# A change to a kernel

A Trainium2 kernel in raw Bass. Each change is traced through the code before it is run; then its result is given, and at the end why.

## The inputs

From the reference program:

~~~python
D_MODEL = 1024
BATCH = 1
SEQ = 1024
DEPTH = 2
N_MIXERS = 2
N_LRU_LAYERS = (DEPTH + N_MIXERS - 1) // N_MIXERS
N_RWKV_LAYERS = DEPTH // N_MIXERS
D_RNN = 1280
LRU_BLOCKS = 10
LRU_BLOCK = D_RNN // LRU_BLOCKS
CONV_WIDTH = 4
LRU_C = 8.0
LRU_MIN_RAD = 0.9
LRU_MAX_RAD = 0.999
RW_HEAD = 64
RW_HEADS = D_MODEL // RW_HEAD
LORA_DECAY = 64
LORA_AAA = 64
LORA_MV = 32
LORA_GATE = 160
N_SHIFT_MIX = 6
RW_GN_EPS = 64e-5
D_FF = ((8 * D_MODEL // 3 + 255) // 256) * 256
D_PLE = 256
RMS_EPS = 1e-6
_first_inputs = first_inputs
_narrow_inputs = first_inputs
DEPTH_2 = 1
D_MIX = D_MODEL
D_SSM = D_MIX // 2
D_ATTN = D_MIX // 2
SSM_GROUP_CH = 16
SSM_GROUPS = D_SSM // SSM_GROUP_CH
SSM_STATE = 64
HEAD_DIM = 64
N_HEADS = D_ATTN // HEAD_DIM
KV_HEADS = 2
Q_PER_KV = N_HEADS // KV_HEADS
WINDOW = 128
BLOCK = 128
EPS = 1e-6
SPLIT_SIZES = (D_SSM, D_SSM, N_HEADS * HEAD_DIM, KV_HEADS * HEAD_DIM, KV_HEADS * HEAD_DIM, D_ATTN)
D_IN = sum(SPLIT_SIZES)
def setup_inputs(seed=0):
    out = dict(first_inputs(seed))
    for name, value in second_inputs(seed + 1).items():
        if name != "x":
            out[name + "_2"] = value
    return out
def setup_inputs(seed=0):
    import zlib
    import numpy as np
    out = dict(_drawn_inputs(seed))
    spreads = {}
    factors = {'ssm_b_glu_2': 8.0, 'attn_sinks_2': 3.68, 'pl_b_gate_2': 8.0}
    for name, (base, spread) in spreads.items():
        noise = np.random.default_rng([zlib.crc32(name.encode()), seed]).standard_normal(out[name].shape)
        drawn = base * np.exp(spread * noise) if base else spread * noise
        out[name] = jnp.asarray(drawn.astype(out[name].dtype))
    for name, factor in factors.items():
        out[name] = (out[name] * factor).astype(out[name].dtype)
    return out
~~~

## The kernel

This version passes the check below. Parts that the changes do not touch are left out, as marked.

~~~python
from contextlib import ExitStack
import concourse.bass as bass
import numpy as np
from concourse import mybir
F32 = mybir.dt.float32
F32R = mybir.dt.float32r
BF16 = mybir.dt.bfloat16
ACT = mybir.ActivationFunctionType
ALU = mybir.AluOpType
AXX = mybir.AxisListType.X
P = 128
T = 1024
# ... lines 13 to 260 left out
def last_blocks_dve(dve, nc, g, sq, rows, add, before=0):
# ... lines 262 to 284 left out
def sum_square(dve, nc, g, q, s, sq, before=0):
# ... lines 286 to 326 left out
        nxt = ctx.enter_context(nc.sbuf_tensor("rw_next", [P, 10, T], F32))
# ... lines 328 to 615 left out
    m.ffn_rows.after = KR
# ... lines 617 to 643 left out
    m.ffn_rows.after = KD
# ... lines 645 to 688 left out
    nxt.after = KD + 2
# ... lines 690 to 1603 left out
def rw_core(nc, g, nxt, small):
    with ExitStack() as ctx:
# ... lines 1606 to 1660 left out
        with nc.Block(no_gpsimd_drain=True) as block:
# ... lines 1662 to 1731 left out
            def _(pe):
# ... lines 1733 to 1744 left out
                def variance(m):
                    pe.wait_ge(g.dev_ready.sem, g.dev_ready.base + m + 1)
                    head_sum(dev, STEP_BANK, g.var_done)
# ... lines 1748 to 1797 left out
                def inverses(m, lev, h):
                    pe.wait_ge(g.x_ready.sem, g.x_ready.base + 2 * LEV * m + 2 * lev + h + 1)
                    if lev == 0:
                        pe.wait_ge(g.ar_ready.sem, g.ar_ready.base + 2 * m + 2)
                    for j in range(NT):
                        for rows in heads:
                            last = nc.tensor.matmul(block_bank(D_BANK + h)[rows, j, :], X[rows, h, j, :], D[rows, h, j, :], start=True, stop=True)
                    last.then_inc(g.d_done.sem, 1)
                def last_corrections(m, h):
                    pe.wait_ge(g.dt_ready.sem, g.dt_ready.base + 2 * LEV * m + 2 * (LAST - 1) + h + 1)
                    for j in range(NT):
                        for rows, below in ((quarters[0], quarters[1]), (quarters[2], quarters[3])):
                            last = nc.tensor.matmul(block_bank(X_BANK + h)[rows, j, :], Nlow[below, h, j, :], DTc[below, h, j, :], start=True, stop=True)
                    last.then_inc(g.x_done.sem, 1)
                def last_inverses(m, h):
                    pe.wait_ge(g.x_ready.sem, g.x_ready.base + 2 * LEV * m + 2 * LAST + h + 1)
                    for j in range(NT):
                        for rows in (quarters[0], quarters[2]):
                            last = nc.tensor.matmul(block_bank(D_BANK + h)[rows, j, :], D[rows, h, j, :], X[rows, h, j, 0:BLK], start=True, stop=True)
                    last.then_inc(g.d_done.sem, 1)
                def solutions(m):
                    for h, b in ((0, X_BANK), (1, D_BANK)):
                        pe.wait_ge(g.dt_ready.sem, g.dt_ready.base + 2 * LEV * (m + 1))
                        pe.wait_ge(g.w_ready.sem, g.w_ready.base + 2 * m + 2)
                        for j in range(NT):
                            for rows in heads:
                                last = nc.tensor.matmul(two_wide(rows, b, j), DT[rows, h, j, :], tok[rows, j, A_:W_ + 1, heads[h]], start=True, stop=True)
                        last.then_inc(g.ug_done.sem, 1)
                def over_tiles(b, done, *terms):
                    for j in range(NT):
                        for n, (lhs, rhs) in enumerate(terms):
                            for cc, rows in enumerate(heads):
                                for h, hd in enumerate(heads):
                                    last = nc.tensor.matmul(bank(b + cc)[hd, j, :], lhs(rows, h, j), rhs(rows, h, j),
                                                            start=n == 0, stop=n == len(terms) - 1)
                    last.then_inc(done.sem, 1)
                def outputs(m, prior, following):
                    kept = lambda kind: lambda rows, h, j: tok[rows, j, kind, heads[h]]
                    w = lambda rows, h, j: GU[rows, h, j, HD:P]
                    rk = lambda rows, h, j: AR[rows, h, j, CH:2 * CH]
                    pe.wait_ge(g.ug_ready.sem, g.ug_ready.base + 2 * m + 2)
                    if prior:
                        pe.wait_ge(g.weighted.sem, g.weighted.base + m)
                    for j in range(NT):
                        for cc, rows in enumerate(heads):
                            for h, hd in enumerate(heads):
                                last = nc.tensor.matmul(two_wide(hd, STEP_BANK + 2 * cc, j), GU[rows, h, j, 0:HD], tok[rows, j, B_:RB_ + 1:RB_ - B_, hd],
                                                        start=True, stop=True)
                    last.then_inc(g.out_hm.sem, 1)
                    over_tiles(X_BANK, g.out_y, (kept(V_), rk), (w, kept(RB_)))
                    if following:
                        pe.wait_ge(g.bonus_ready.sem, g.bonus_ready.base + m + 2)
                    over_tiles(SUM_BANK, g.out_z, (kept(B_), w), (kept(K_), kept(V_)))
                pe.wait_ge(g.mask_loaded.sem, g.mask_loaded.base + 16)
                for m in range(KD):
                    prior, following = m > 0, m + 1 < KD
                    pe.wait_ge(g.hat_go.sem, g.hat_go.base + m + 1)
                    if prior:
                        pe.wait_ge(g.y1_ready.sem, g.y1_ready.base + m)
                    gram(X_BANK, at, bt, g.gram_n)
                    if not prior:
                        pe.wait_ge(g.bonus_ready.sem, g.bonus_ready.base + 1)
                    pe.wait_ge(g.hat_ready.sem, g.hat_ready.base + m + 1)
                    for j in range(NT):
                        transposes(m, j)
                        if prior and j:
                            step(m - 1, j if j < 4 else j + 1)
                        if j == 3:
                            pe.wait_ge(g.prep_ready.sem, g.prep_ready.base + m + 1)
                            pe.wait_ge(g.n_ready.sem, g.n_ready.base + m + 1)
                            gram(X_BANK, bt, rt, g.gram_rb)
                            if prior:
                                step(m - 1, 4)
                    gram_ar(m)
                    if prior:
                        step(m - 1, 9)
                    pe.wait_ge(g.rb_ready.sem, g.rb_ready.base + m + 1)
                    for h in (0, 1):
                        corrections(m, 0, h)
                        if prior:
                            step(m - 1, 10 + h)
                    first_solution(m)
                    for h in (0, 1):
                        inverses(m, 0, h)
                        if prior:
                            step(m - 1, 12 + h)
                    for h in (0, 1):
# ... lines 1885 to 1899 stand in the diff
                        corrections(m, 3, h)
                    for h in (0, 1):
                        inverses(m, 3, h)
                    for h in (0, 1):
                        last_corrections(m, h)
                    for h in (0, 1):
                        last_inverses(m, h)
                    if prior:
                        pe.wait_ge(g.y_ready.sem, g.y_ready.base + m)
                    solutions(m)
                    if following:
                        bonus_sum(m + 1)
                    outputs(m, prior, following)
                pe.wait_ge(g.y1_ready.sem, g.y1_ready.base + KD)
                pe.wait_ge(g.mt_ready.sem, g.mt_ready.base + KD)
                for cc in range(1, NC):
                    step(KD - 1, cc)
                variance(KD - 1)
            @block.scalar
            def _(act):
                def key_copy(m):
                    act.wait_ge(g.rw_loaded.sem, g.rw_loaded.base + 48 * (m + 1))
                    nc.scalar.activation(kk, kx, ACT.Copy, scale=col(g, "k_k", m))
                def key_square(m):
                    if m:
                        act.wait_ge(g.tr_done.sem, g.tr_done.base + NT * m)
                    nc.scalar.activation(t1, kx, ACT.Square, scale=col(g, "k_k", m)).then_inc(g.kksq_ready.sem, 1)
                def decay(m):
                    act.wait_ge(g.scanned.sem, g.scanned.base + m + 1)
                    nc.scalar.activation(e1, c, ACT.Exp, scale=DECAY)
                def growth(m):
                    nc.scalar.activation(e2, c, ACT.Exp, scale=-DECAY).then_inc(g.risen.sem, 1)
                def blend(m):
                    act.wait_ge(g.risen.sem, g.risen.base + m + 1)
                    act.wait_ge(g.cum_ready.sem, g.cum_ready.base + m + 1)
                    nc.scalar.activation(bv, a, ACT.Identity, scale=col(g, "k_a", m), bias=k_rest[:, m:m + 1]).then_inc(g.blend_ready.sem, 1)
                def decay_until(m):
                    act.wait_ge(g.cum_ready.sem, g.cum_ready.base + m + 1)
                    nc.scalar.activation(sw, sw, ACT.Exp, scale=DECAY).then_inc(g.exp_ready.sem, 1)
                key_rates, deviation_rates = (g.ps[:, b:b + 2, :] for b in (SUM_BANK, STEP_BANK))
                def log_key(m):
                    act.wait_ge(g.kksum_done.sem, g.kksum_done.base + m + 1)
                    nc.scalar.activation(key_rates, key_rates, ACT.Ln, scale=float(HD), bias=tiny).then_inc(g.kklog_ready.sem, 1)
                def inverse_key(m):
                    act.wait_ge(g.kklog_ready.sem, g.kklog_ready.base + m + 1)
                    nc.scalar.activation(key_rates, key_rates, ACT.Exp, scale=-0.5).then_inc(g.kkinv_ready.sem, 1)
                def log_variance(m):
                    act.wait_ge(g.var_done.sem, g.var_done.base + m + 1)
                    nc.scalar.activation(deviation_rates, deviation_rates, ACT.Ln, bias=norm_eps).then_inc(g.log_ready.sem, 1)
                def inverse_deviation(m):
                    act.wait_ge(g.log_ready.sem, g.log_ready.base + m + 1)
                    nc.scalar.activation(deviation_rates, deviation_rates, ACT.Exp, scale=-0.5).then_inc(g.gn_ready.sem, 1)
                def squares(m):
                    act.wait_ge(g.y_ready.sem, g.y_ready.base + m + 1)
                    nc.scalar.activation(dev, y2, ACT.Square).then_inc(g.dev_ready.sem, 1)
                def keep_tokens(m, j):
                    act.wait_ge(g.tr_done.sem, g.tr_done.base + NT * m + j + 1)
                    nc.scalar.activation(tok[:, j, 0:4, :], g.ps[:, TR_BANK[j], :].rearrange("p (u s) -> p u s", u=4), ACT.Copy).then_inc(g.tr_read.sem, 1)
                def keep_correction(m, lev, h):
                    act.wait_ge(g.x_done.sem, g.x_done.base + 2 * LEV * m + 2 * lev + h + 1)
                    ins = nc.scalar.activation(X[:, h, :, 0:BLK], block_bank(X_BANK + h), ACT.Copy, scale=upper)
                    if lev < LAST:
                        ins = nc.scalar.activation(X[:, h, :, BLK:CH], block_bank(X_BANK + h), ACT.Copy, scale=lower)
                    ins.then_inc(g.x_ready.sem, 1)
                for m in range(KD):
                    prior, following = m > 0, m + 1 < KD
                    act.wait_ge(g.gram_n.sem, g.gram_n.base + m + 1)
                    nc.scalar.activation(both_of(Nlow), both(X_BANK)[:, :, 0:BLK], ACT.Copy)
                    nc.scalar.activation(both_of(Nc), both(X_BANK)[:, :, BLK:CH], ACT.Copy, scale=lower).then_inc(g.n_ready.sem, 1)
                    for j in range(NT):
                        keep_tokens(m, j)
                    keep_correction(m, 0, 0)
                    keep_correction(m, 0, 1)
                    for h, hd in enumerate(heads):
                        act.wait_ge(g.w1_done.sem, g.w1_done.base + 2 * m + h + 1)
                        nc.scalar.activation(tok[:, :, W_, hd], bank(SUM_BANK + h), ACT.Copy).then_inc(g.w_ready.sem, 1)
                    if following:
                        key_copy(m + 1)
                        decay(m + 1)
                    keep_correction(m, 1, 0)
                    if following:
                        key_square(m + 1)
                    keep_correction(m, 1, 1)
                    if following:
# ... lines 1984 to 1998 stand in the diff
                    keep_correction(m, LAST, 0)
                    if following:
                        decay_until(m + 1)
                    keep_correction(m, LAST, 1)
                    if prior:
                        inverse_deviation(m - 1)
                    for h, b in ((0, X_BANK), (1, D_BANK)):
                        act.wait_ge(g.ug_done.sem, g.ug_done.base + 2 * m + h + 1)
                        nc.scalar.activation(GU[:, h], g.ps[:, b:b + 2, :].rearrange("p b (j s) -> p (b j) s", j=4), ACT.Copy).then_inc(g.ug_ready.sem, 1)
                    act.wait_ge(g.out_y.sem, g.out_y.base + m + 1)
                    nc.scalar.activation(paired_chunks(y1), pair(X_BANK), ACT.Copy).then_inc(g.y1_ready.sem, 1)
                    if prior:
                        act.wait_ge(g.normed.sem, g.normed.base + m)
                    act.wait_ge(g.out_z.sem, g.out_z.base + m + 1)
                    nc.scalar.activation(paired_chunks(dev), pair(SUM_BANK), ACT.Copy).then_inc(g.z_ready.sem, 1)
                squares(KD - 1)
                log_variance(KD - 1)
                inverse_deviation(KD - 1)
            @block.vector
            def _(dve):
                link = lambda ins: ch.link(dve, ins)
                def decay_sum(m, part):
                    quarter = slice(part * T // 4, (part + 1) * T // 4)
                    if part == 0:
                        dve.wait_ge(g.rw_loaded.sem, g.rw_loaded.base + 48 * (m + 1))
                    ins = nc.vector.tensor_tensor_scan(c[:, quarter], reset[:, quarter], sw[:, quarter], 0.0, ALU.mult, ALU.add)
                    if part == 3:
                        ins.then_inc(g.scanned.sem, 1)
                def decay_before(m, part):
                    half = slice(part * HALF, (part + 1) * HALF)
                    if part == 0:
                        dve.wait_ge(g.scanned.sem, g.scanned.base + m + 1)
                    ins = nc.vector.tensor_tensor(sw[:, half], c[:, half], sw[:, half], ALU.subtract)
                    if part:
                        ins.then_inc(g.cum_ready.sem, 1)
                def unit_key(m):
                    dve.wait_ge(g.kkinv_ready.sem, g.kkinv_ready.base + m + 1)
                    nc.vector.scalar_tensor_tensor(halves(kk), g.ps[:, SUM_BANK:SUM_BANK + 2, :], 1e12, halves(kk), ALU.min, ALU.mult).then_inc(g.unit_ready.sem, 1)
                def key_rate(m):
                    dve.wait_ge(g.blend_ready.sem, g.blend_ready.base + m + 1)
                    nc.vector.tensor_tensor(kx, kx, bv, ALU.mult).then_inc(g.key_ready.sem, 1)
                def receiver_key(m):
                    dve.wait_ge(g.key_ready.sem, g.key_ready.base + m + 1)
                    dve.wait_ge(g.rv_loaded.sem, g.rv_loaded.base + 32 * (m + 1))
                    nc.vector.scalar_tensor_tensor(bv, r, col(g, "r_k", m), kx, ALU.mult, ALU.mult).then_inc(g.rk_ready.sem, 1)
                def unit_rate(m):
                    dve.wait_ge(g.unit_ready.sem, g.unit_ready.base + m + 1)
                    link(nc.vector.tensor_tensor(a, a, kk, ALU.mult))
                def bonus_read(m):
                    dve.wait_ge(g.rksum_done.sem, g.rksum_done.base + m + 1)
                    if m > 1:
                        dve.wait_ge(g.normed.sem, g.normed.base + m - 1)
                    b = SUM_BANK if m else D_BANK
                    nc.vector.scalar_tensor_tensor(halves(bonus[m % 2]), g.ps[:, b:b + 2, :], float(HD), halves(v), ALU.mult, ALU.mult).then_inc(g.bonus_ready.sem, 1)
                def scaled(m):
                    dve.wait_ge(g.exp_ready.sem, g.exp_ready.base + m + 1)
                    nc.vector.scalar_tensor_tensor(at, kk, -1.0, sw, ALU.mult, ALU.mult)
                    nc.vector.tensor_tensor(bt, a, e2, ALU.mult)
                    nc.vector.tensor_tensor(kt, kx, e2, ALU.mult).then_inc(g.hat_go.sem, 1)
                def receiver(m):
                    nc.vector.tensor_tensor(rt, r, e1, ALU.mult).then_inc(g.prep_ready.sem, 1)
                def first_state(m):
                    dve.wait_ge(g.z_ready.sem, g.z_ready.base + m + 1)
                    nc.vector.tensor_copy(st[:, 1, :], z[:, 0, :]).then_inc(g.st_ready.sem, 1)
                def first_y(m):
                    if m:
                        dve.wait_ge(g.att_ready.sem, g.att_ready.base + m)
                    nc.vector.tensor_copy(y2[:, 0:CH], y1[:, 0:CH])
                def state(m, cc):
                    now_c = slice(cc * CH, (cc + 1) * CH)
                    dve.wait_ge(g.st_done.sem, g.st_done.base + m * (NC - 1) + cc)
                    if cc < NC - 1:
                        nc.vector.tensor_tensor(st[:, (cc + 1) % 2, :], step_bank(cc)[:, 0:CH], z[:, cc, :], ALU.add).then_inc(g.st_ready.sem, 1)
                    ins = nc.vector.tensor_tensor(y2[:, now_c], step_bank(cc)[:, CH:2 * CH], y1[:, now_c], ALU.add)
                    if cc == NC - 1:
                        ins.then_inc(g.y_ready.sem, 1)
                def group_norm(m):
                    dve.wait_ge(g.gn_ready.sem, g.gn_ready.base + m + 1)
                    nc.vector.scalar_tensor_tensor(halves(y2), halves(y2), col(g, "ln_w", m), g.ps[:, STEP_BANK:STEP_BANK + 2, :], ALU.mult, ALU.mult).then_inc(g.weighted.sem, 1)
                def group_bias(m):
# ... lines 2079 to 2085 left out
                    link(nc.vector.tensor_tensor(both_of(D), both_of(Nc), mask_block(0), ALU.mult))
                def first_eye(m):
                    link(nc.vector.tensor_tensor(both_of(D), both_of(D), mask_block(1), ALU.add))
                def first_transpose(m):
                    nc.vector.transpose(inv[:, 1, :], inv[:, 0, :]).then_inc(g.d0_ready.sem, 1)
                def masked_rb(m):
                    dve.wait_ge(g.gram_rb.sem, g.gram_rb.base + m + 1)
                    nc.vector.tensor_tensor(tok[:, :, RB_, :].rearrange("p j (h s) -> p h j s", h=2), pair(X_BANK),
                                            narrow("inclT").rearrange("p (a o) s -> p a o s", a=1).broadcast_to([P, 2, NT, CH]), ALU.mult).then_inc(g.rb_ready.sem, 1)
                def masked_ar(m, h):
                    dve.wait_ge(g.gram_ar.sem, g.gram_ar.base + m + 1)
                    src = g.ps[:, AR_BANK[h]:AR_BANK[h] + 2, :].rearrange("p a b -> p (a b)").rearrange("p (j x) -> p j x", j=NT)
                    nc.vector.tensor_tensor(AR[:, h], src, masks_ar, ALU.mult).then_inc(g.ar_ready.sem, 1)
                def grow(m, lev, h):
                    part = slice(h * HALF // 2, (h + 1) * HALF // 2)
                    dve.wait_ge(g.d_done.sem, g.d_done.base + 2 * LEV * m + 2 * lev + h + 1)
                    nc.vector.tensor_tensor(D[:, h], block_bank(D_BANK + h), D[:, h], ALU.add).then_inc(g.d_ready.sem, 1)
                    dve.wait_ge(g.d_ready.sem, g.d_ready.base + 2 * (LEV - 1) * m + 2 * lev + h + 1)
                    nc.vector.transpose(inv[:, 1, part], inv[:, 0, part]).then_inc(g.dt_ready.sem, 1)
                def whole(m, h):
                    dve.wait_ge(g.d_done.sem, g.d_done.base + 2 * LEV * m + 2 * LAST + h + 1)
                    dve.wait_ge(g.blocks_ready.sem, g.blocks_ready.base + 2 * m + h + 1)
                    nc.vector.scalar_tensor_tensor(DT[:, h, :, BLK:CH], block_bank(D_BANK + h), upper, DT[:, h, :, BLK:CH], ALU.mult, ALU.add).then_inc(g.dt_ready.sem, 1)
                scaled(0)
                bonus_read(0)
                receiver(0)
                dve.wait_ge(g.mask_loaded.sem, g.mask_loaded.base + 16)
                for m in range(KD):
                    prior, following = m > 0, m + 1 < KD
                    if prior:
                        first_state(m - 1)
                        first_y(m - 1)
                        state(m - 1, 1)
                    compact(m)
                    if prior:
                        state(m - 1, 2)
                    first_pairs(m)
                    if prior:
                        state(m - 1, 3)
                    first_eye(m)
                    if prior:
                        state(m - 1, 4)
                    first_transpose(m)
                    if prior:
                        state(m - 1, 5)
                    masked_rb(m)
                    if prior:
                        state(m - 1, 6)
                    if following:
                        decay_sum(m + 1, 0)
                    if prior:
                        state(m - 1, 7)
                    if following:
                        decay_sum(m + 1, 1)
                    if prior:
                        state(m - 1, 8)
                    if following:
                        decay_sum(m + 1, 2)
                        decay_sum(m + 1, 3)
                    masked_ar(m, 0)
                    if prior:
                        state(m - 1, 9)
                    masked_ar(m, 1)
                    if prior:
                        state(m - 1, 10)
                    if following:
                        decay_before(m + 1, 0)
                    if prior:
                        state(m - 1, 11)
                    if following:
                        decay_before(m + 1, 1)
                    grow(m, 0, 0)
                    if prior:
                        state(m - 1, 12)
                    grow(m, 0, 1)
                    if prior:
                        state(m - 1, 13)
                        state(m - 1, 14)
                        state(m - 1, 15)
                    grow(m, 1, 0)
# ... lines 2166 to 2174 stand in the diff
                    whole(m, 0)
                    whole(m, 1)
                    if prior:
# ... lines 2178 to 2184 stand in the diff
                    if following:
                        bonus_read(m + 1)
                    dve.wait_ge(g.out_hm.sem, g.out_hm.base + m + 1)
                    nc.vector.tensor_tensor(paired_chunks(ht), hm[:, :, :, CH:2 * CH], paired_chunks(rt), ALU.add).then_inc(g.ht_ready.sem, 1)
                    dve.wait_ge(g.rate_ready.sem, g.rate_ready.base + m + 1)
                    nc.vector.tensor_tensor(paired_chunks(end[:, 5, :]), hm[:, :, :, 0:CH], paired_chunks(end[:, 5, :]), ALU.add).then_inc(g.mt_ready.sem, 1)
                    if following:
                        dve.wait_ge(g.ht_ready.sem, g.ht_ready.base + m + 1)
                        receiver(m + 1)
                first_state(KD - 1)
                first_y(KD - 1)
                for cc in range(1, NC):
                    state(KD - 1, cc)
                group_norm(KD - 1)
                group_bias(KD - 1)
        for s, n in RW_COUNTS:
            g.signals[s].base += n
RW_COUNTS = ([(s, KD) for s in ("cum_ready risen exp_ready blend_ready kksq_ready kksum_done kkinv_ready rk_ready rksum_done prep_ready "
                                "kklog_ready log_ready hat_go hat_ready bonus_ready weighted normed y_ready dev_ready var_done gn_ready att_ready "
                                "gram_n gram_rb gram_ar rb_ready out_hm out_y out_z ht_ready mt_ready "
                                "y1_ready z_ready rate_ready scanned key_ready unit_ready n_ready nc_ready d0_ready").split()]
             + [(s, 2 * KD) for s in "w1_done w_ready ug_done ug_ready blocks_ready ar_ready".split()]
             + [(s, 10 * KD) for s in "x_done x_ready d_done dt_ready".split()]
             + [("d_ready", 8 * KD), ("off_ready", 8 * KD), ("tr_done", NT * KD), ("tr_read", NT * KD), ("st_ready", (NC - 1) * KD), ("st_done", (NC - 1) * KD),
                ("mask_loaded", 16), ("rw_loaded", 48 * KD), ("rv_loaded", 32 * KD), ("gate_loaded", 16 * KD), ("att_stored", 16 * KD),
                ("rest_ready", 1)])
NH = 8
WIN = 2 * P
MASKED = -1e30
U_, Q_, KEY_, VAL_, ZS_, ZA_ = 0, 4, 8, 9, 10, 14
NPROJ = 18
UNITS = 2 * NH
ROW_OF = [*range(Q_, Q_ + 4), KEY_, VAL_, *range(ZA_, ZA_ + 4), *range(U_, U_ + 4), *range(ZS_, ZS_ + 4)]
NS = 16
ROUND = 1.5 * 2.0 ** 23
TWO_PI = 6.283185
PI_PARTS = (6.28125, 0.0019353071693331003, 1.0253131677018246e-11)
LN2_PARTS = (0.693359375, -2.12194440e-4)
def bias_constants():
    q, s = np.meshgrid(np.arange(P), np.arange(WIN), indexing="ij")
    dist = q + P - s
    out = np.zeros((P, NH, WIN), np.float32)
    for h in range(NH):
        out[:, h] = np.where((dist >= 0) & (dist < P), -(2.0 ** (-8.0 * (h + 1) / NH)) * dist, MASKED)
    return out * np.float32(HD ** 0.5)
class Slots:
    def __init__(self, low, high):
        self.low, self.high = low, high
    def __getitem__(self, key):
        rows, at, cols = key
        first = at.start if isinstance(at, slice) else at
        if isinstance(first, int) and first >= KD:
            return self.high[rows, slice(first - KD, at.stop - KD) if isinstance(at, slice) else at - KD, cols]
        return self.low[rows, at, cols]
def second_block(nc, g):
    with ExitStack() as ctx:
        low = ctx.enter_context(nc.sbuf_tensor("b2_low", [P, KD, T], F32))
        with ExitStack() as mid:
            proj = Slots(low, mid.enter_context(nc.sbuf_tensor("b2_high", [P, NPROJ - KD, T], F32)))
            t = Shared()
            s5_small(mid, nc, g, t)
            with nc.Block(no_gpsimd_drain=True) as block:
                mixer_map(nc, g, proj, t)
                b2_in(nc, g, block, proj, t)
                s5(nc, g, block, proj, t)
            glu(nc, g, proj)
            b2_out(nc, g, proj)
        post(nc, g, low)
def mixer_map(nc, g, proj, t):
    at = lambda name, shape, kib, dt=F32: placed(nc, g, name, shape, kib, dt)
    pair = lambda ap: ap.rearrange("p (a w) -> p a w", a=2)
    groups = lambda ap: ap.rearrange("p (a s c) -> p a s c", a=2, s=NS)
    t.gains = at("b2_gains", [P, KD], 73.5)
    t.norm = at("b2_small", [P, 6, NT], 73.5625)
    t.soft = at("at_small", [P, 4, 2, 4], 73.75)
    t.xh, t.xl = at("b2_xh", [P, KD, T], 74, F32R), at("b2_xl", [P, KD, T], 106, F32R)
    t.score = at("at_score", [P, 2, 4, WIN], 138)
    t.vtok = at("at_vtok", [P, NT, P], 146)
    t.time = at("s5_time", [P, NCH], 150)
    t.bias = g.h[:, 0:2, :].rearrange("p a (b w) -> p (a b) w", w=WIN)
# ... lines 2265 to 3154 left out
    g.cum_ready = signal("cum_ready")
# ... lines 3156 to 3165 left out
    g.unit_ready = signal("unit_ready")
# ... lines 3167 to 3204 left out
    g.blend_ready = signal("blend_ready")
# ... lines 3206 to 3417 left out
~~~

## The check

Each version is built for the chip and then run in the instruction-level simulator with its race detector on. The run must end, and the outputs must be finite and agree with the reference within bounds. A version can fail by a data race, a semaphore race, a deadlock, NaN or inf, wrong values, a read of memory that it has not written, or a refusal by the build. The simulator fills memory that was never written with NaN and refuses most reads of bytes that still belong to an earlier tile.

## Change 1, to the kernel above

~~~diff
--- before.py
+++ after.py
@@ -1885,15 +1885,15 @@
                         corrections(m, 1, h)
                         if prior:
                             step(m - 1, 14 + h)
-                    for h in (0, 1):
-                        inverses(m, 1, h)
+                    inverses(m, 1, 0)
                     if following:
                         pe.wait_ge(g.w_ready.sem, g.w_ready.base + 2 * m + 2)
                         key_sum(m + 1)
+                    inverses(m, 1, 1)
+                    if prior:
+                        variance(m - 1)
                     for h in (0, 1):
                         corrections(m, 2, h)
-                    if prior:
-                        variance(m - 1)
                     for h in (0, 1):
                         inverses(m, 2, h)
                     for h in (0, 1):
@@ -1984,15 +1984,15 @@
                         growth(m + 1)
                     if prior:
                         squares(m - 1)
-                    keep_correction(m, 2, 0)
                     if following:
                         log_key(m + 1)
-                    keep_correction(m, 2, 1)
                     if prior:
                         log_variance(m - 1)
-                    keep_correction(m, 3, 0)
+                    keep_correction(m, 2, 0)
+                    keep_correction(m, 2, 1)
                     if following:
                         inverse_key(m + 1)
+                    keep_correction(m, 3, 0)
                     keep_correction(m, 3, 1)
                     if following:
                         blend(m + 1)
@@ -2166,9 +2166,10 @@
                     grow(m, 1, 1)
                     grow(m, 2, 0)
                     grow(m, 2, 1)
-                    grow(m, 3, 0)
                     if following:
                         unit_key(m + 1)
+                        unit_rate(m + 1)
+                    grow(m, 3, 0)
                     grow(m, 3, 1)
                     if following:
                         key_rate(m + 1)
@@ -2178,7 +2179,6 @@
                         group_norm(m - 1)
                     if following:
                         receiver_key(m + 1)
-                        unit_rate(m + 1)
                         scaled(m + 1)
                     if prior:
                         group_bias(m - 1)
~~~

### Trace

1. Hunks in order.
 - PE: `key_sum(m + 1)` and its `w_ready` wait move between `inverses(m, 1, 0)` and `inverses(m, 1, 1)`. `variance(m - 1)` moves ahead of `corrections(m, 2, h)`. This touches SUM_BANK, STEP_BANK, `kksum_done` and `var_done`.
 - ACT: `log_key(m + 1)` and `log_variance(m - 1)` now stand before both level-2 `keep_correction` calls, and `inverse_key(m + 1)` stands before `keep_correction(m, 3, 0)`.
 - DVE: `unit_key(m + 1)` moves before `grow(m, 3, 0)`, and `unit_rate(m + 1)` moves up beside it, out of its place after `receiver_key(m + 1)`. This touches `kk`, `a` and `unit_ready`.

2. Can PE and ACT now block each other over the key sum? Take m=0. ACT issues `keep_correction(0,1,0)`, `key_square(1)`, then `keep_correction(0,1,1)`. PE's `inverses(0,1,0)` needs `x_ready` 2*1+0+1 = 3, which the first supplies. The body of `key_sum` is left out; its natural input `kksq_ready` comes from `key_square(1)`, which does not depend on a later PE instruction. The printed wait, `w_ready` >= 2, is met by the two W_ copies earlier on ACT. `inverses(0,1,1)` needs 4, from a copy whose `x_done` was already issued. No cycle appears.

3. Does `log_variance(m - 1)` before the level-2 copies hang? Take m=1. It waits `var_done` 1, from `variance(0)`, which waits `dev_ready` 1, from `squares(0)`, earlier on ACT. `squares(0)` waits `y_ready` 1, from `state(0, 15)`, which DVE issues before `grow(1, 1, 0)`. Its PE source `step(0, 15)` stands beside `corrections(1, 1, 1)`, before `variance(0)`. The chain runs forward. That same `y_ready` follows the last `step_bank` read by `state`, so the STEP_BANK write is held behind it.

4. Does `unit_key(m + 1)` before `grow(m, 3, 0)` hang? It waits `kkinv_ready` m+2 at index m+1 (1+1 = 2 for m=0), from `inverse_key(1)`. ACT issues that after the two level-2 copies, which need PE's `corrections(0, 2, h)`, ahead of any level-3 work. No reliance on `grow(0,3,0)` is seen, so this also closes.

5. Who else uses `a` when `unit_rate` rewrites it? The write is `nc.vector.tensor_tensor(a, a, kk, ALU.mult)`, gated by `unit_ready` only. The other reader is ACT's `nc.scalar.activation(bv, a, ACT.Identity, ... bias=k_rest...)` in `blend`, which needs the loaded `a`, not `a*kk`.

6. Before the change, the read was protected: `blend` increments `blend_ready`; `key_rate` waits for it and increments `key_ready`; `receiver_key` waits `key_ready`; `unit_rate` followed it on DVE. After the change, DVE runs `unit_key(1)`, `unit_rate(1)`, `grow(0,3,0)`, `grow(0,3,1)`, `key_rate(1)`. The wait on `blend_ready` now comes after the write.

7. Does some other edge put `blend(1)` before `unit_rate(1)`? `unit_rate` depends on `unit_key`, that on `inverse_key(1)`. ACT issues `inverse_key(1)`, `keep_correction(0,3,0)`, `keep_correction(0,3,1)` and only then `blend(1)`. The semaphore therefore certifies work older than `blend`. `link` is a chain on DVE and adds no ACT completion.

8. Is the opposite order enforced? `blend(1)` waits `risen` 2 and `cum_ready` 2, from `growth` and `decay_before`, both well earlier. The preceding copy waits for level-3 `x_done`, made by `corrections(0,3,1)`. The wait inside `corrections` is left out, but PE issues it before `inverses(0,3,0)`, whose `d_done` releases `grow(0,3,0)`. It cannot need `grow(0,3,0)`, the first DVE signal after `unit_rate` apart from what `link` raises for its own queue. Level-2 signals precede `unit_rate`. The overview in the Trainium skill says engines run in parallel unless a semaphore orders them, so the pair is unordered.

9. Middle and last trips: the same order holds for every m with `following`, up to m=KD-2; at m=KD-1 neither call is issued. Even if the DVE write always landed first, `bv` would hold k_a*a*kk + rest, which is wrong.

10. Other uses: `bt` reads `a` in `scaled`, later on DVE and behind `exp_ready`, and `unit_key` writes `kk` before `scaled` reads it. These are unaffected.

11. Weighing: the PE and ACT moves hold on the printed lines. The DVE write of `a` against the ACT read in `blend` is unordered on every schedule, first for m+1 = 1. Wrong values are the consequence, but the race detector should meet the unordered pair first. The forecast is a data race on `a`.

Verdict before the run: it fails with a data race (chance of passing: 3 in 100).

### Result

The version failed with a data race.

~~~text
RaceCondition: Single-core race (core 0)
WRITE(rw_next) without proper synchronization with prior op READ(rw_next) which is Activation instruction #646, but this WRITE is only synchronized with Activation instructions through #641.
Prior Instruction I-14258 : ACT Activation wait:S[cum_ready]>=2 out=[dt.float32@rw_next_set+5120:[[10240, 128], [1, 1024]]] in=[dt.float32@rw_next_set+1024:[[10240, 128], [1, 1024]], dt.float32@rw_small_set+1:[[24, 128], [1, 1]], dt.float32@vectors_set+237:[[356, 128], [1, 1]], 0] func=ActivationFunctionType.Identity  update:S[blend_ready]++1
Current Instruction I-14896 : DVE TensorTensor wait:S[unit_ready]>=2 out=[dt.float32@rw_next_set+1024:[[10240, 128], [1, 1024]]] in=[dt.float32@rw_next_set+1024:[[10240, 128], [1, 1024]], dt.float32@rw_next_set+8192:[[10240, 128], [1, 1024]]] op=AluOpType.mult  update:S[dve_chain]++1
~~~

## Trying a fix

Steps 6 and 7 found it: I-14258 is `blend(1)` reading `a`, I-14896 is `unit_rate(1)` rewriting it, gated only by `unit_ready` >= 2; activations are certified through #641, the read is #646. The moved `unit_rate` must follow a `blend_ready` wait, first met in `key_rate`.

~~~diff
--- before.py
+++ after.py
@@ -2169,9 +2169,9 @@
                     if following:
                         unit_key(m + 1)
-                        unit_rate(m + 1)
                     grow(m, 3, 0)
                     grow(m, 3, 1)
                     if following:
                         key_rate(m + 1)
+                        unit_rate(m + 1)
                     whole(m, 0)
                     whole(m, 1)
~~~

`key_rate(m + 1)` makes DVE wait until `blend(m + 1)` has finished, so the following `unit_rate` overwrites `a` only after that read. It still precedes `scaled`, and no signal count changes. `unit_key` and the other moves stay early. The remaining risk is a second race hidden in left-out PE helpers or the Pool code, around SUM_BANK or `a`; nothing printed points to one. Chance of passing: 88 in 100.

The patched version passed the check.

The run confirms that the race on `a` is gone and that no further fault shows in the simulator; the patched version was not run on a chip. The patch cures the fault. It gives up only the place of `unit_rate` beside `unit_key`: the call now follows both level-3 `grow` calls and `key_rate`, still ahead of `whole` and `receiver_key`. The PE and ACT moves and the early `unit_key` stay.

## Why change 1 failed

The deciding rule is in the overview of the Trainium skill: engines run in parallel, and unsynced access to the same memory is a real hazard. Before the change `unit_rate` stood after `key_rate`, whose `blend_ready` wait held the DVE queue until the read of `a` was complete. The failing version could also give wrong values on a chip: if the write lands first, `blend` computes `bv` from `a*kk` in place of `a`, and the key rate is wrong (not run).

The trace in hindsight. The forecast of the trace was right. Steps 6 and 7 decided it. The gap of five from #641 to #646 agrees with the order in step 7: two activations in each of the two level-3 `keep_correction` calls (3 is below LAST), then `blend(1)`. Step 11 overstates: "Wrong values are the consequence" holds only if the write comes before or during the read; no run shows it. The counts recomputed as 3 and 4 for `x_ready` and 2 for `kkinv_ready` are right. Steps 2 and 8 rested partly on left-out bodies, `key_sum` and `corrections`. The patched version keeps the PE and ACT moves and passes, so the no-hang findings of steps 2 to 4 stand in the simulator.

To carry over. When an overwrite is moved earlier on its engine, list the other engines' readers of the old value and check that each reader's completion still comes before the write, through one wait or a chain of them. A semaphore raised by an earlier instruction of the reader's queue does not by itself cover the reader.
